# A change to a kernel

A Trainium2 kernel in raw Bass. Each change is traced through the code before it is run; then its result is given, and at the end why.

## The inputs

From the reference program:

~~~python
D_MODEL = 1024
BATCH = 1
SEQ = 512
DEPTH = 1
HEAD_DIM = D_MODEL // 16
RET_HEADS = 8
NSA_HEADS = 8
NSA_KV_GROUPS = 2
HEADS_PER_GROUP = NSA_HEADS // NSA_KV_GROUPS
RET_WIDTH = RET_HEADS * HEAD_DIM
NSA_WIDTH = NSA_HEADS * HEAD_DIM
MIX_WIDTH = RET_WIDTH + NSA_WIDTH
KV_WIDTH = NSA_KV_GROUPS * HEAD_DIM
RET_CHUNK = 128
RET_ROPE_BASE = 10000.0
NSA_ROPE_BASE = 500000.0
ROPE_DIM = HEAD_DIM // 4
CMP_BLOCK = 32
CMP_STRIDE = 16
CMP_HIDDEN = 256
SLC_BLOCK = 64
SLC_TOPK = 16
WINDOW = 512
NSA_QBLK = 64
NEG = -1e30
BIG = 1e9
EPS = 1e-6
SPLITS = (RET_WIDTH, RET_WIDTH, RET_WIDTH, RET_WIDTH, NSA_WIDTH, 6 * KV_WIDTH, 3 * NSA_HEADS, NSA_WIDTH)
PROJ_WIDTH = sum(SPLITS)
CHUNK = 64
HEAD_DIM_2 = 64
H_SB = 8
H_CH = 8
W_SB = H_SB * HEAD_DIM_2
W_CH = H_CH * HEAD_DIM_2
MIX_WIDTH_2 = W_SB + W_CH
LOOKBACK = 8
BAND = (LOOKBACK + 1) * CHUNK
REL_CLIP = 128
Q_BLOCK = 128
D_FF = 2816
PLE_DIM = 256
NEG_INF = -1e30
_drawn_inputs = setup_inputs
def setup_inputs(seed=0):
    out = dict(first_inputs(seed))
    for name, value in second_inputs(seed + 1).items():
        if name != "x":
            out[name + "_2"] = value
    return out
def setup_inputs(seed=0):
    import zlib
    import numpy as np
    out = dict(_drawn_inputs(seed))
    spreads = {}
    factors = {'g_post': 2.729,
     'cmp_pe_k': 8.0,
     'cmp_w1_k': 2.773,
     'cmp_w2_k': 2.838,
     'cmp_pe_v': 4.865,
     'rel_bias_2': 8.0,
     'g_ffn2_pre_2': 2.855,
     'g_ffn2_post_2': 4.161}
    for name, (base, spread) in spreads.items():
        noise = np.random.default_rng([zlib.crc32(name.encode()), seed]).standard_normal(out[name].shape)
        drawn = base * np.exp(spread * noise) if base else spread * noise
        out[name] = __import__('jax').numpy.asarray(drawn.astype(out[name].dtype))
    for name, factor in factors.items():
        out[name] = (out[name] * factor).astype(out[name].dtype)
    return out
~~~

## The kernel

This version passes the check below. Parts that the changes do not touch are left out, as marked.

~~~python
from contextlib import ExitStack
import numpy as np
import concourse.bass as bass
from concourse import mybir
P = 128
SEQ = 512
DM = 1024
KT = DM // P
TT = SEQ // P
HD = 64
NH = 8
FF = 2816
# ... lines 13 to 31 left out
D_P1, D_P2, D_F1, D_D1, D_P5, D_P6, D_F2, D_D2, D_PP, D_PG = 0, 32, 40, 84, 108, 132, 140, 184, 208, 210
# ... lines 33 to 42 left out
def build(nc, a):
    with ExitStack() as ctx:
        base = nc.sbuf_base
        base = (base + 63) // 64 * 64
        KB = 1024
        OFF_X = base
        OFF_U = OFF_X + 16 * KB
# ... lines 50 to 59 left out
        UL = at("UL", OFF_U + 16 * KB, [P, KT, SEQ], F32R)
# ... lines 61 to 78 left out
        MRH, MRL = hb("MRH", 0, [P, 4, SEQ], F32R), hb("MRL", 8, [P, 4, SEQ], F32R)
# ... lines 80 to 88 left out
        KPH, KPL = hb("KPH", 48, [P, 4, P], F32R), hb("KPL", 50, [P, 4, P], F32R)
        SCT = at("SCT", OFF_U + 4 * KB, [P, 2, SEQ])
        HIDT = hb("HIDT", 62, [P, 2, 2, 62])
        SCB = at("SCB", OFF_U, [P, TT, NH, 32])
        QAH, QAL = hb("QAH", 0, [P, 4, SEQ], F32R), hb("QAL", 8, [P, 4, SEQ], F32R)
        KAH, KAL = hb("KAH", 16, [P, 4, SEQ], F32R), hb("KAL", 24, [P, 4, SEQ], F32R)
        VAH, VAL = hb("VAH", 32, [P, 4, SEQ], F32R), hb("VAL", 40, [P, 4, SEQ], F32R)
        QBH, QBL = hb("QBH", 48, [P, 4, SEQ], F32R), hb("QBL", 56, [P, 4, SEQ], F32R)
        KBH, KBL = hb("KBH", 64, [P, 4, SEQ], F32R), hb("KBL", 72, [P, 4, SEQ], F32R)
        VBH, VBL = hb("VBH", 80, [P, 4, SEQ], F32R), hb("VBL", 88, [P, 4, SEQ], F32R)
        YA, YB = hb("YA", 0, [P, 4, SEQ]), hb("YB", 8, [P, 4, SEQ])
        SQA = hb("SQA", 16, [P, 4, SEQ])
        MBH, MBL = hb("MBH", 16, [P, 4, SEQ], F32R), hb("MBL", 24, [P, 4, SEQ], F32R)
        MAH = at("MAH", OFF_U, [P, 4, SEQ], F32R)
        MAL = at("MAL", OFF_U + 8 * KB, [P, 4, SEQ], F32R)
# ... lines 104 to 110 stand in the diff
        for n in range(2):
            KEPT[f"w{n}"] = tuple(at(f"KEPT_W{n}{part}", OFF_WH + (2 * n + part) * 4 * KB, [P, 1024], F32R) for part in range(2))
        TAIL_AT = ((0, 44), (3, 47), (6, 50), (9, 53), (12, 56), (16, 19), (22, 25), (28, 60))
        TAIL_H = [hb(f"TAIL_H{m}", kb, [P, TAIL], F32R) for m, (kb, _) in enumerate(TAIL_AT)]
        TAIL_L = [hb(f"TAIL_L{m}", kb, [P, TAIL], F32R) for m, (_, kb) in enumerate(TAIL_AT)]
        EP = hb("EP", 0, [P, KT, SEQ])
        YE = hb("YE", 32, [P, KT, SEQ])
        T = [at(f"T{n}", OFF_T + n * 2 * KB, [P, SEQ]) for n in range(12)]
        FC = [at(f"FC{n}", OFF_T + (4 + 2 * n) * 2 * KB, [P, 16, 2, NC]) for n in range(2)]
        AH = at("AH", OFF_WH, [P, 4, SEQ], F32R)
        AL = at("AL", OFF_WH + 8 * KB, [P, 4, SEQ], F32R)
        W_S = [at(f"W_S{n}", OFF_WH + (12 + 2 * n) * KB, [P, SEQ]) for n in range(2)]
        POSI = at("POSI", OFF_T + 11 * 2 * KB, [P, SEQ], I32)
        SQ = at("SQ", OFF_U + 16 * KB, [P, 2, SEQ])
        CROW = at("CROW", OFF_T + 4 * 2 * KB, [P, DM])
# ... lines 126 to 159 left out
        B = [nc.alloc_psum_tensor(f"B{n}", [P, SEQ], F32) for n in range(8)]
# ... lines 161 to 168 left out
        w_hi, w_lo, mm = sem("w_hi"), sem("w_lo"), sem("mm")
        class Chain:
            def __init__(self, eng, name):
                self.eng, self.sem, self.n = eng, sem(name), 0
            def done(self, ins):
# ... lines 174 to 183 left out
        def wait(eng, s, value):
            if value > 0:
                eng.wait_ge(*((s.sem, s.base + value) if isinstance(s, Event) else (s, value)))
        uses, last = {}, {}
        def use(phase, index, bank, event, value):
            uses[phase, index] = (bank, last.get(bank))
            last[bank] = (event, value)
        def plan_banks():
            n, gates = 0, 0
            for d in range(32):
                if P1_KIND[d] == ROT:
                    use("p1", d, n % 3, E["q_copy"], P1_ROT[d] + 1)
                elif P1_KIND[d] == GATE:
                    gates += 1
                    use("p1", d, n % 3, E["gates"], gates)
                elif P1_KIND[d] == CMP:
                    use("p1", d, n % 3, E["k_flat"], 8 * (d - 20 + 1))
                n += P1_KIND[d] != TOK
            for first, up, down, t, n0 in (("p2", "f1", "d1", 0, 0), ("p6", "f2", "d2", 4, FT)):
                if first == "p6":
# ... lines 204 to 210 stand in the diff
                for m in range(8):
                    use(down, m, DOWN_BANK[m], E["y_copy"], 8 * (t + 3) + SECOND_HALF.index(m) + 1)
            for m in range(8):
                use("pp", m, m % 4, E["ep"], m + 1)
            for n in range(16):
                use("pg", n, n % 4, E["pl_s"], n + 1)
        def mm3(out, lh, ll, rh, rl, start, stop, **kw):
            nc.tensor.matmul(out, lh, rh, start=start, stop=False, **kw)
            nc.tensor.matmul(out, lh, rl, start=False, stop=False, **kw)
            return nc.tensor.matmul(out, ll, rh, start=False, stop=stop, **kw)
        E = {n: Event(n) for n in (
            "silu_c converted ada_dot shift gain_cols x_sq angle sines x_stats x_ln x_rstd u_t u_hi u_lo "
            "y_copy y_sq y_sum y_st y_ln y_rstd y_t x_new nu_hi nu_lo n_sq n_sum n_st n_ln n_rstd half "
            "q_copy q_swap q_rot q_hi q_lo v_hi v_lo k_flat gates "
            "ret_s ret_p ret_hi ret_lo ret_pv gn_x gn_c gn_sq gn_g gn_v gn_ln gn_std gn_m gn_hi gn_lo "
# ... lines 226 to 230 left out
        pl_y, at_x, at_m, at_hi, at_lo = (Event(n) for n in "pl_y at_x at_m at_hi at_lo".split())
        f_g, f_s, f_u, f_h, f_hh, f_hl = (sem(n) for n in "f_g f_s f_u f_h f_hh f_hl".split())
        NSA = {n: Event("nsa_" + n) for n in "s max exp rec sc tr hi lo pv".split()}
        BAND = {n: Event("", NSA[n], 64) for n in "s max exp rec sc tr hi lo pv".split()}
        SBN = {n: Event("sbn_" + n) for n in "y sq sum st ln std m hi lo".split()}
        BDN = {n: Event("", SBN[n], {"y": 8, "st": 2, "sum": 2, "ln": 1, "std": 1}.get(n, 4)) for n in "y sq sum st ln std m hi lo".split()}
# ... lines 237 to 239 left out
        R_BANK = [B[3], B[4], B[5], B[6]]
# ... lines 241 to 256 left out
        def kept_weights(phase, m):
            return (TAIL_H[m], TAIL_L[m]) if phase in ("d1", "d2") else KEPT[KEPT_AT[phase][m]]
        PHASE_OF = {}
        for phase, d0 in (("p2", D_P2), ("d1", D_D1 + 16), ("p6", D_P6), ("d2", D_D2 + 16), ("pg", D_PG)):
            for m in range(8):
                PHASE_OF[d0 + m] = (phase, m)
# ... lines 263 to 274 left out
        def band_unit(h, i):
            L = (i + 1) * P
# ... lines 277 to 286 left out
        def _(sp):
            def load(d, slot):
                for d0 in (D_D1, D_D2):
                    if d0 <= d < d0 + 24:
                        part, m = divmod(d - d0, 8)
                        w = TAIL if part == 2 else 1024
                        sp.dma_start(RAW[:, slot, 0:w], a["stream"][d0 + 3 * m + part, :, 0:w]).then_inc(raw_here[slot], 16)
# ... lines 294 to 326 left out
        def _(pool):
# ... lines 328 to 343 left out
            pool.wait_ge(mm, D_P2)
            for kv in range(2):
                fetch(W1[:, kv, :, :], a["w1"][kv], w1_here)
# ... lines 347 to 349 left out
            scale_weights(NSA_UNITS, NSA)
# ... lines 351 to 386 left out
            pool.wait_ge(mm, D_P6)
            fetch(BIAS[:, :, :], a["bias"], bias_here)
            def drop_later(tile, done):
                done.mark(nc.gpsimd.affine_select(out=tile[:, 0:P], in_=tile[:, 0:P], pattern=[[1, P]],
# ... lines 391 to 404 left out
            scale_weights(BAND_UNITS, BAND)
            sum_heads(BDN)
# ... lines 407 to 418 left out
        def _(act):
# ... lines 420 to 426 left out
            def hi_of_weights(d):
                act.wait_ge(raw_here[d % SLOTS], 16 * (d // SLOTS + 1))
                if d in PHASE_OF:
                    phase, m = PHASE_OF[d]
                    hi = kept_weights(phase, m)[0]
                    if phase in ("d1", "d2"):
                        act.wait_ge(mm, d - m - (8 if m < 5 else 0))
                    f(hi[:, :], RAW[:, d % SLOTS, 0:hi.shape[1]], ACT.Copy).then_inc(w_hi, 1)
                else:
                    f(WH[:, d % SLOTS, :], RAW[:, d % SLOTS, :], ACT.Copy).then_inc(w_hi, 1)
# ... lines 437 to 440 left out
            def y_out(t, n, bank, Y, m=None):
                m = n if m is None else m
                y_square(t, n, bank[:, cols_of(t)])
                E["y_copy"].mark(f(Y[:, m, cols_of(t)], bank[:, cols_of(t)], ACT.Copy))
# ... lines 445 to 486 left out
            hi_of_weights(0)
# ... lines 488 to 491 left out
            hi_of_weights(1)
            hi_of_weights(2)
# ... lines 494 to 497 left out
            hi_of_weights(3)
            for d in range(32):
                if 4 <= d + 2 < 32:
                    hi_of_weights(d + 2)
# ... lines 502 to 508 left out
                bank = B[uses["p1", d][0]] if kind != TOK else None
# ... lines 510 to 526 left out
            for m in range(25):
                if 1 <= m < 17:
                    L = SEQ - P * ((m - 1) % 4)
# ... lines 530 to 568 left out
            def softmax_pairs(units, tag, ahead):
                N = len(units) // 2
                for m in range(N + 6):
# ... lines 572 to 579 left out
                    if m < N:
                        for s in range(2):
                            u = 2 * m + s
                            L, S = units[u]["L"], S_RING[u % 8]
                            wait(act, tag["max"], u + 1)
                            if units[u]["bias"] is None:
                                wait(act, tag["tr"], u - 7)
                                src, scale = S_BANK[u % 4], 1.0
                            else:
                                src, scale = S, -1.0
                            tag["exp"].mark(f(S[:, 0:L], src[:, 0:L], ACT.Exp, scale=scale,
                                              bias=NMAX[:, u % 8:u % 8 + 1], accum_out=SUMS[:, u % 8:u % 8 + 1]))
            def nsa_ahead(m):
                if m >= 12 and (m - 12) % 8 == 0:
                    j = (m - 12) // 8
                    for s in range(2):
                        wait(act, NSA["pv"], 16 * j + 15 + s)
                        wait(act, at_lo, (j // 2) * (1 + s))
                        at_x.mark(f(T[10 + s][pair_rows(j), :], B[s][0:HD, :], ACT.Copy))
                if m in (21, 37):
# ... lines 600 to 614 stand in the diff
                for m in range(8):
                    act.wait_ge(mm, d0 + m + 1)
                    if m == 0:
                        hi_of_weights(up)
                        hi_of_weights(up + 1)
                    elif m < 3:
                        hi_of_weights(up + m + 1)
                    y_out(t + 1, m, B[uses[phase, 8 + m][0]], Y_H)
                    for k in ((), (), (0,), (1, 2), (3, 4), (5, 6), (7,), ())[m]:
                        next_hi(t, k, scale)
                y_rms(t + 1)
            def mlp_up(d0, n0, t, scale):
                for k in range(KT):
                    next_hi(t, k, scale)
                    if k == 3:
# ... lines 630 to 632 left out
                for j in range(4):
                    if j >= 2:
                        hi_of_weights(d0 + j + 2)
# ... lines 636 to 641 left out
                c4 = d0 // 4
# ... lines 643 to 653 left out
            def mlp_down(d0, t, scale):
                table_set(EXP_LN_SET)
                for c in range(16):
                    hi_of_weights(d0 + c + 2)
# ... lines 658 to 660 left out
                for m in range(8):
                    if m + 2 < 8:
                        hi_of_weights(d0 + 16 + m + 2)
                    wait(act, E["half"], 4 * t + m + 1)
                    y_out(t, m, B[DOWN_BANK[m]], Y_U)
                hi_of_weights(d0 + 24)
                for n, m in enumerate(SECOND_HALF):
                    act.wait_ge(mm, d0 + 16 + n + 1)
# ... lines 669 to 671 left out
                    if n == 1:
                        hi_of_weights(d0 + 25)
                    for k in ((), (), (0,), (1, 2), (3,), (4, 5), (6,), (7,))[n]:
                        next_hi(t, k, scale)
                    if scale is None and n in (2, 4):
                        hi_of_weights(D_PG + n // 2 - 1)
            project_out("p2", D_P2, 0, VECS[:, V_F1PRE:V_F1PRE + 8], D_F1)
# ... lines 679 to 681 left out
            hi_of_weights(D_P5 + 2)
            for k in range(KT):
                next_hi(3, k, VECS[:, V_MPRE:V_MPRE + 8])
                if k == 1:
                    hi_of_weights(D_P5 + 3)
# ... lines 687 to 690 left out
            for c in range(24):
                d = D_P5 + c
                if 2 <= c < 22:
                    hi_of_weights(d + 2)
# ... lines 695 to 705 left out
            def head_out(tag, h, Y, done, count):
                p = h // 2
                wait(act, done, count)
# ... lines 709 to 712 left out
            def heads_rstd(tag, bank, tile):
                wait(act, tag["st"], 2)
                tag["ln"].mark(f(tile[:, :], bank[:, :], ACT.Ln, scale=1.0 / SEQ, bias=EPS))
                wait(act, tag["ln"], 1)
                tag["std"].mark(f(tile[:, :], tile[:, :], ACT.Exp, scale=-0.5))
            def heads_hi(tag, p, tiles, MH):
                wait(act, tag["m"], p + 1)
                tag["hi"].mark(f(MH[:, p, :], tiles[p % 2][:, :], ACT.Copy))
            table_set(EXP_LN_SET)
            for n in range(32 + 6):
                if 4 <= n < 36:
                    u = n - 4
                    L = P * (u % 4 + 1)
# ... lines 726 to 728 left out
                if 5 <= n < 37:
                    u = n - 5
                    L = P * (u % 4 + 1)
# ... lines 732 to 734 left out
                if n < 32:
                    L = P * (n % 4 + 1)
                    z = Z_RING[n % 4][:, 0:L]
                    wait(act, E["sb_m"], n + 1)
                    chain.done(f(z, z, ACT.Exp))
# ... lines 740 to 746 left out
                    E["sb_sph"].mark(f(SPH[:, o:o + L], SP_RING[u % 4][:, 0:L], ACT.Copy))
                if n >= 12 and n % 4 == 0:
                    h = (n - 12) // 4
                    if h < 7:
                        head_out(SBN, h, YA, E["sb_pv"], 4 * h + 4)
            head_out(SBN, 7, YA, E["sb_pv"], 32)
            def band_ahead(m):
                if m == 1:
                    heads_rstd(SBN, B[7], T[11])
                if m in (4, 6, 8, 10):
                    heads_hi(SBN, (m - 4) // 2, T[2:4], MAH)
                if m >= 8 and m % 4 == 0:
                    p = (m - 8) // 4
                    for s in range(2):
# ... lines 761 to 769 stand in the diff
            mlp_up(D_F2, 22, 5, VEC2[:, V2_F2PRE:V2_F2PRE + 8])
            mlp_down(D_D2, 6, None)
            for m in range(KT + 2):
                if m < KT:
                    if m % 4 == 3:
                        act.wait_ge(mm, D_PP + m // 4 + 1)
                    else:
                        wait(act, E["pp"], m - m // 4 + 1)
                    E["ep"].mark(f(EP[:, m, :], B[uses["pp", m][0]][:, :], ACT.Copy))
                if m == 1:
                    y_rms(7)
                if m >= 2:
                    next_hi(7, m - 2, None)
                if m in (4, 6, 8):
                    hi_of_weights(D_PG + m // 2)
            for n in range(17):
# ... lines 786 to 789 left out
                if n < 16:
                    m, t = n % 8, 8 + n // 8
                    if n < 3:
                        hi_of_weights(D_PG + 5 + n)
                    if n < 8:
                        wait(act, E["half"], 32 + n + 1)
# ... lines 796 to 798 left out
                    E["pl_s"].mark(f(T[m % 2][:, cols_of(t)], B[uses["pg", n][0]][:, cols_of(t)], ACT.Sigmoid))
# ... lines 800 to 805 left out
        def _(dve):
# ... lines 807 to 809 left out
            def lo_of_weights(d):
                dve.wait_ge(w_hi, d + 1)
                if d in PHASE_OF:
                    hi, lo = kept_weights(*PHASE_OF[d])
                    tt(lo[:, :], RAW[:, d % SLOTS, 0:hi.shape[1]], hi[:, :], ALU.subtract).then_inc(w_lo, 1)
                else:
                    tt(WL[:, d % SLOTS, :], RAW[:, d % SLOTS, :], WH[:, d % SLOTS, :], ALU.subtract).then_inc(w_lo, 1)
            def next_u(t, n, Y, gain, scale, last_stage=False):
# ... lines 818 to 825 left out
                if n >= 2 and not last_stage:
                    k = n - 2
                    wait(dve, E["nu_hi"], 8 * t + k + 1)
                    if scale is None:
                        E["nu_lo"].mark(tt(UL[:, k, h], X[:, k, h], UH[:, k, h], ALU.subtract))
                    else:
                        E["nu_lo"].mark(stt(UL[:, k, h], X[:, k, h], scale[:, k:k + 1], UH[:, k, h], ALU.mult, ALU.subtract))
            dve.wait_ge(pos_here, 16 * 2)
            chain.done(v.tensor_copy(T[10][:, :], POSI[:, :]))
            def reduced(r, q):
                chain.done(ts(q, r, 1.0 / TWO_PI, ROUND, ALU.mult, ALU.add))
                chain.done(ts(q, q, ROUND, None, ALU.subtract))
                for part in TWO_PI_PARTS:
                    chain.done(stt(r, q, -part, r, ALU.mult, ALU.add))
                E["angle"].mark(ts(r, r, PI, -PI, ALU.min, ALU.max))
            chain.done(ts(T[8][:, :], T[10][:, :], COLS[:, 0:1], None, ALU.mult))
            chain.done(ts(T[3][:, :], T[10][:, :], COLS[:, 1:2], None, ALU.mult))
# ... lines 843 to 848 left out
            def modulation(first, end):
                for m in range(first, end):
# ... lines 851 to 855 left out
                ins = tt(MOD[:, first:end], DOTS[:, first:end], VECS[:, V_BADA + first:V_BADA + end], ALU.add)
                E["shift"].mark(ins) if end <= KT else chain.done(ins)
            def u_low(k):
                wait(dve, E["u_hi"], k + 1)
                E["u_lo"].mark(stt(UL[:, k, :], X[:, k, :], MOD[:, k:k + 1], UH[:, k, :], ALU.add, ALU.subtract))
# ... lines 861 to 864 left out
            lo_of_weights(0)
# ... lines 866 to 869 left out
            for n in range(4):
# ... lines 871 to 873 left out
                if n == 0:
                    lo_of_weights(1)
                    lo_of_weights(2)
                u_low(2 * n)
                u_low(2 * n + 1)
            lo_of_weights(3)
            def finish_tables(n):
                wait(dve, E["sines"], 2 * n + 2)
                ts(T[2 * n + 1][:, :], T[2 * n + 1][:, :], COLS[:, 2:3], None, ALU.mult)
                chain.done(tt(T[2 * n][:, :], T[2 * n][:, :], T[2 * n][:, :], ALU.mult))
                chain.done(ts(T[2 * n][:, :], T[2 * n][:, :], -2.0, 1.0, ALU.mult, ALU.add))
            finish_tables(0)
            for d in range(32):
                if 4 <= d + 2 < 32:
                    lo_of_weights(d + 2)
# ... lines 889 to 897 left out
                if kind == CMP:
                    dve.wait_ge(mm, d + 1)
                    kv = d - 20
                    bank = B[uses["p1", d][0]]
# ... lines 902 to 918 left out
                if d in ROT_DONE:
# ... lines 920 to 924 left out
                    chain.done(tt(T[11][:, :], B[3][:, :], S[:, :], ALU.mult))
# ... lines 926 to 928 left out
            def compressed_keys_values():
                wait(dve, E["cmp_kv"], 1)
                for g in range(2):
                    rows = slice(64 * g, 64 * g + 64)
                    tt(KCF[rows, 1, 0:NC], B[6][rows, g * NC:(g + 1) * NC], T[2][rows, NC:SEQ:16], ALU.mult)
                    chain.done(tt(KCF[rows, 2, 0:NC], B[6][rows, 64 + g * NC:64 + (g + 1) * NC], T[3][rows, NC:SEQ:16], ALU.mult))
                    chain.done(tt(KCF[rows, 0, 0:NC], KCF[rows, 1, 0:NC], KCF[rows, 2, 0:NC], ALU.add))
# ... lines 936 to 947 left out
            for m in range(26):
# ... lines 949 to 952 left out
                if m < 16:
                    L = SEQ - P * (m % 4)
# ... lines 955 to 959 left out
                if 1 <= m < 17:
                    L = SEQ - P * ((m - 1) % 4)
# ... lines 962 to 969 left out
                if m == 17:
# ... lines 971 to 973 left out
                    chain.done(v.memset(HV4[:, :, :, :, :], 0.0))
                    for KP in (KPH, KPL):
                        chain.done(v.tensor_copy(KP[:, :, :], BD[:, :, :, :].rearrange("p g j e -> p (g j e)").rearrange("p (j c) -> p j c", j=4)))
# ... lines 977 to 981 left out
                if 13 <= m <= 25 and (m - 13) % 4 == 0:
                    p = (m - 13) // 4
                    wait(dve, E["gn_hi"], p + 1)
                    E["gn_lo"].mark(tt(MRL[:, p, :], GM[:, p, :], MRH[:, p, :], ALU.subtract))
# ... lines 986 to 991 left out
            chain.done(ins)
            mx, sm = STAT[:, 0:4, :], STAT[:, 4:8, :]
            chain.done(v.tensor_reduce(mx, SCB[:, :, :, :], AX.X, ALU.max))
            E["cmp_sub"].mark(tt(SCB[:, :, :, :], SCB[:, :, :, :], mx.unsqueeze(3).broadcast_to([P, TT, NH, 32]), ALU.subtract))
            wait(dve, E["cmp_exp"], 1)
            chain.done(v.tensor_reduce(sm, SCB[:, :, :, :], AX.X, ALU.add))
            chain.done(tt(SCB[:, :, :, :], SCB[:, :, :, :], over_heads(1, NH), ALU.mult))
            chain.done(v.reciprocal(sm, sm))
            chain.done(tt(sm, sm, GLS[:, :, 0:24:3], ALU.mult))
            E["cmp_p"].mark(tt(SCB[:, :, :, :], SCB[:, :, :, :], sm.unsqueeze(3).broadcast_to([P, TT, NH, 32]), ALU.mult))
            def softmax_pairs(units, tag, ahead):
                N = len(units) // 2
                for m in range(N + 6):
# ... lines 1005 to 1017 left out
                    if 3 <= m < N + 3:
                        for s in range(2):
# ... lines 1020 to 1022 left out
                            tag["lo"].mark(tt(AL2[:, u % 4, 0:(i + 1) * P], PT_BANK[s][:, 0:(i + 1) * P],
                                              AH2[:, u % 4, 0:(i + 1) * P], ALU.subtract))
                    if 1 <= m < N + 1:
                        for s in range(2):
                            u = 2 * (m - 1) + s
                            wait(dve, tag["exp"], u + 1)
                            tag["rec"].mark(v.reciprocal(RECS[:, u % 8:u % 8 + 1], SUMS[:, u % 8:u % 8 + 1]))
            def nsa_ahead(m):
                if m in (20, 36):
                    for s in range(2):
                        p = m // 36 + 2 * s
                        wait(dve, at_x, 4 * (m // 36) + 3 + s)
                        at_m.mark(tt(T[10 + s][:, :], T[10 + s][:, :], RG[:, 1, p, :], ALU.mult))
                if m in (21, 37):
                    for s in range(2):
# ... lines 1038 to 1049 stand in the diff
                wait(dve, E["y_rstd"], t + 1)
                for n in range(KT + 2):
                    next_u(t, n, Y_H, gain, scale)
                    if n < 8 and n % 2 == 0:
                        lo_of_weights(up + n // 2)
                wait(dve, E["y_rstd"], t + 2)
                for n in range(KT + 2):
                    next_u(t + 1, n, Y_H, gain, scale)
                wait(dve, E["n_rstd"], t + 2)
            def mlp_up(d0, n0):
                for j in range(4):
                    if j >= 2:
                        lo_of_weights(d0 + j + 2)
                    at_n = n0 + j // 2 + 1
                    dve.wait_ge(mm, d0 + j + 1)
# ... lines 1065 to 1074 left out
                with dve.Fori(1, 11) as i:
                    for j in range(4):
                        nxt = (j + 2) % 4
                        dve.wait_ge(w_hi, i * 4 + (d0 + j + 3))
                        tt(WL[:, nxt, :], RAW[:, nxt, :], WH[:, nxt, :], ALU.subtract).then_inc(w_lo, 1)
                        at_n = n0 + j // 2 + 1
                        dve.wait_ge(mm, i * 4 + (d0 + j + 1))
# ... lines 1082 to 1091 left out
            def mlp_down(d0, t, gain, scale):
                for c in range(22):
                    lo_of_weights(d0 + c + 2)
# ... lines 1095 to 1097 left out
                lo_of_weights(d0 + 24)
                wait(dve, E["y_rstd"], t + 1)
                for n in range(KT + 2):
                    next_u(t, n, Y_U, gain, scale)
                    if n == 2:
                        lo_of_weights(d0 + 25)
                    if scale is None and n in (4, 6):
                        lo_of_weights(D_PG + n // 2 - 2)
            wait(dve, E["gate_cols"], 1)
            project_out(D_P2, 0, GC, VECS[:, V_F1PRE:V_F1PRE + 8], D_F1)
            mlp_up(D_F1, 0)
            chain.done(ts(SC[:, :], VECS[:, V_F1POST:V_F1POST + 8], 0.5, None, ALU.mult))
            mlp_down(D_D1, 2, SC, VECS[:, V_MPRE:V_MPRE + 8])
            wait(dve, E["y_rstd"], 4)
            lo_of_weights(D_P5 + 2)
            for n in range(KT + 2):
                next_u(3, n, Y_U, SC, VECS[:, V_MPRE:V_MPRE + 8])
                if n == 3:
                    lo_of_weights(D_P5 + 3)
            wait(dve, E["n_rstd"], 4)
            n = 0
            for c in range(24):
                d = D_P5 + c
                if 2 <= c < 22:
                    lo_of_weights(d + 2)
# ... lines 1123 to 1133 left out
                else:
                    dve.wait_ge(mm, d + 1)
                    wait(dve, E["p5_lo"], n - 1)
                    q = stt(T[n % 2][:, :], B[uses["p5", n][0]][:, :], P5_SCALE[n], T[6][:, :], ALU.mult, ALU.mult)
# ... lines 1138 to 1141 left out
            for n in range(32 + 8):
                if n < 32:
                    L = P * (n % 4 + 1)
# ... lines 1145 to 1147 left out
                if 1 <= n < 33:
                    u = n - 1
                    L = P * (u % 4 + 1)
# ... lines 1151 to 1159 left out
                if 6 <= n < 38:
                    u = n - 6
                    L = P * (u % 4 + 1)
                    wait(dve, E["sb_hi"], u + 1)
                    E["sb_lo"].mark(tt(AL[:, u % 4, 0:L], P_RING[u % 4][:, 0:L], AH[:, u % 4, 0:L], ALU.subtract))
            def heads_scaled(tag, p, Y, gain, tile, tiles):
                wait(dve, tag["lo"], p - 1)
                tag["m"].mark(stt(tiles[p % 2][:, :], Y[:, p, :], VEC2[:, gain + p:gain + p + 1], tile[:, :], ALU.mult, ALU.mult))
            def heads_lo(tag, p, tiles, MH, ML):
                wait(dve, tag["hi"], p + 1)
                tag["lo"].mark(tt(ML[:, p, :], tiles[p % 2][:, :], MH[:, p, :], ALU.subtract))
            def band_ahead(m):
                if m in (3, 5, 7, 9):
                    wait(dve, SBN["std"], 1)
                    heads_scaled(SBN, (m - 3) // 2, YA, V2_SB, T[11], T[2:4])
                if m in (4, 6, 8, 10):
# ... lines 1176 to 1184 stand in the diff
                    heads_scaled(BDN, p, YB, V2_BAND, T[10], T[4:6])
                if p >= 1:
                    heads_lo(BDN, p - 1, T[4:6], MBH, MBL)
            project_out(D_P6, 4, VECS[:, V_MPOST:V_MPOST + 8], VEC2[:, V2_F2PRE:V2_F2PRE + 8], D_F2)
            mlp_up(D_F2, 22)
            chain.done(ts(SC[:, :], VEC2[:, V2_F2POST:V2_F2POST + 8], 0.5, None, ALU.mult))
            mlp_down(D_D2, 6, SC, None)
            wait(dve, E["y_rstd"], 8)
            for n in range(KT + 2):
                next_u(7, n, Y_U, SC, None)
                if n in (3, 5, 7):
                    lo_of_weights(D_PG + n // 2 + 1)
            PLE_GAIN = VEC2[:, V2_PLE:V2_PLE + 8]
            for n in range(16):
                m, h = n % 8, cols_of(n // 8)
                if n < 3:
                    lo_of_weights(D_PG + 5 + n)
# ... lines 1202 to 1213 left out
        def _(pe):
# ... lines 1215 to 1218 left out
            def y_stats(t):
                h = cols_of(t)
                wait(pe, E["y_sum"], 6 * t + 6)
                if t in (3, 7):
                    wait(pe, E["y_copy"], 8 * t + 8)
# ... lines 1224 to 1237 left out
            def bank_of(phase, n):
                bank, freed = uses[phase, n]
                if freed is not None:
                    wait(pe, *freed)
                return B[bank]
            def feature_chunk(d, out, uh, ul):
                pe.wait_ge(w_lo, d + 1)
                for k in range(KT):
                    ins = mm3(out[:, :], wtile(WH, d, k), wtile(WL, d, k), uh(k), ul(k), k == 0, k == KT - 1)
                ins.then_inc(mm, 1)
            def first_chunks(n):
                pe.wait_ge(w_lo, 1)
                keep_clock(20, WH[:, 0, 0:SEQ], B[7])
                for k in range(KT):
                    wait(pe, E["u_lo"], k + 1)
                    for d in range(n):
                        if k == 0:
                            pe.wait_ge(w_lo, d + 1)
                        ins = mm3(bank_of("p1", d)[:, :], wtile(WH, d, k), wtile(WL, d, k), UH[:, k, :], UL[:, k, :],
# ... lines 1257 to 1267 stand in the diff
                        between()
                    ks = slice(k * P, (k + 1) * P)
                    ins = mm3(out[:, h], hi[:, ks], lo[:, ks], uh(k)[:, h], ul(k)[:, h], k == 0, k == KT - 1)
                if done is mm:
                    ins.then_inc(mm, 1)
                elif done is not None:
                    done.mark(ins)
            def u_ready(t):
                return lambda k: wait(pe, E["nu_lo"], 8 * t + k + 1)
            def token_chunk(d, q, N):
                pe.wait_ge(w_lo, d + 1)
                for kk in range(2):
                    k = 2 * q + kk
                    for t in range(TT):
                        cols = slice(t * P, (t + 1) * P)
                        ins = mm3(B[4 + t][:, 0:N], UH[:, k, cols], UL[:, k, cols], wtile(WH, d, kk, N), wtile(WL, d, kk, N),
                                  k == 0, k == KT - 1)
                ins.then_inc(mm, 1)
            u_in = (lambda k: UH[:, k, :]), (lambda k: UL[:, k, :])
# ... lines 1287 to 1289 left out
            for d in range(32):
# ... lines 1291 to 1298 left out
                else:
                    out = bank_of("p1", d)
# ... lines 1301 to 1334 left out
            for m in range(22):
                if m < 16:
# ... lines 1337 to 1339 left out
                    done = score_pair([R_BANK[(2 * m + s) % 4][:, 0:L] for s in range(2)],
                                      [(KRH[pair_rows(s), p, cols], KRL[pair_rows(s), p, cols]) for s in range(2)],
                                      [(QRH[pair_rows(s), p, kj * P:], QRL[pair_rows(s), p, kj * P:]) for s in range(2)], True)
                    for ins in done:
                        E["ret_s"].mark(ins)
                if 2 <= m < 18:
                    p, kj = divmod(m - 2, 4)
                    L = SEQ - P * kj
# ... lines 1348 to 1389 left out
            def softmax_pairs(units, tag, ahead, first):
                N = len(units) // 2
                for m in range(N + 4):
                    ahead(m)
                    if m < N:
                        pair = units[2 * m:2 * m + 2]
                        L = pair[0]["L"]
                        outs = [S_BANK[(2 * m + s) % 4] for s in range(2)]
                        wait(pe, tag["max" if pair[0]["bias"] is not None else "exp"], 2 * m - 2)
# ... lines 1399 to 1401 left out
                    if 3 <= m < N + 3:
                        for s in range(2):
                            u = 2 * (m - 3) + s
                            wait(pe, tag["sc"], u + 1)
                            wait(pe, tag["lo"], u - 1)
# ... lines 1407 to 1410 left out
                    if m >= 4:
                        for s in range(2):
# ... lines 1413 to 1415 left out
                            started = first(m - 4, s)
                            wait(pe, tag["lo"], u + 1)
# ... lines 1418 to 1422 left out
                if m == 2:
                    wait(pe, E["cmp_p"], 1)
                    wait(pe, E["cmp_bd"], 8)
                    for g in range(2):
                        for i in range(TT):
                            ins = nc.tensor.transpose(PT_BANK[g][:, i * P:(i + 1) * P], SCB[:, i, 4 * g:4 * g + 4, :], IDENT)
                    E["cmp_t"].mark(ins)
                if m == 3:
                    wait(pe, E["cmp_tc"], 2)
                    wait(pe, E["gn_x"], 8)
            def nsa_first(m, s):
                if m % 8 == 0:
                    wait(pe, at_x, 2 * (m // 8 - 1) + s + 1)
                    mat(B[s][0:HD, :], BD[:, s, m // 8, :], PTC[:, s, :], start=True, stop=False, skip_group_check=True)
                return True
# ... lines 1438 to 1446 stand in the diff
            def mlp_up(phase, d0, n0, t):
                for j in range(4):
                    between = None
                    if j == 0:
                        between = lambda: y_stats(t + 1)
                    half_chunk(d0 + j, bank_of(phase, j), *u_in, t, None, between=between,
                               ready=u_ready(t) if j == 0 else None)
                n_stats(t)
                for j in range(4):
                    half_chunk(d0 + j, B[j], *u_in, t + 1, mm, ready=u_ready(t + 1) if j == 0 else None)
                    if j == 1:
                        n_stats(t + 1)
                with pe.Fori(1, 11) as i:
                    for j in range(4):
                        pe.wait_ge(w_lo, i * 4 + (d0 + j + 1))
                        pe.wait_ge((f_g, f_u)[j % 2], i * 2 + (n0 + j // 2 - 1))
                        for k in range(KT):
                            ins = mm3(B[j][:, :], wtile(WH, j, k), wtile(WL, j, k), UH[:, k, :], UL[:, k, :], k == 0, k == KT - 1)
                        ins.then_inc(mm, 1)
            def mlp_down(phase, d0, t, hidden):
                wait(pe, E["y_rstd"], t)
                wait(pe, E["n_rstd"], t)
                for part in range(2):
                    for m in range(8):
                        d = d0 + 8 * part + m
                        pe.wait_ge(w_lo, d + 1)
                        out = bank_of(phase, m) if part == 0 else B[DOWN_BANK[m]]
# ... lines 1474 to 1476 left out
                            ins = mm3(out[:, :], wtile(WH, d, k), wtile(WL, d, k), HH[:, 8 * part + k, :], HL[:, 8 * part + k, :],
                                      part == 0 and k == 0, False, skip_group_check=True)
                        ins.then_inc(mm, 1)
                pe.wait_ge(f_hl, hidden + FT)
                for n in range(16):
                    m, h = SECOND_HALF[n - 8] if n >= 8 else n, cols_of(n // 8)
                    hi, lo = kept_weights(phase, m)
                    pe.wait_ge(w_lo, d0 + 16 + m + 1)
                    if n >= 8:
                        wait(pe, E["y_copy"], 8 * t + m + 1)
                    for k in range(FT - 16):
                        ks = slice(k * P, (k + 1) * P)
                        if n == 9 and k == 5:
                            wait(pe, E["y_copy"], 8 * t + 9)
                            y_stats(t)
# ... lines 1492 to 1501 stand in the diff
                half_chunk(D_P5 + j, bank_of("p5", j), *u_in, 2, None, ready=u_ready(2) if j == 0 else None,
                           between=(lambda: y_stats(3)) if j == 0 else None)
            n_stats(2)
            for j in range(4):
                half_chunk(D_P5 + j, B[j], *u_in, 3, mm, ready=u_ready(3) if j == 0 else None)
                if j == 1:
                    n_stats(3)
            n = 4
            for c in range(4, 24):
                d = D_P5 + c
                if P5_KIND[c] == TOK:
                    if c == 8:
                        wait(pe, E["rt"], 1)
                    if c == 20:
                        wait(pe, E["p5_vlo"], 4)
                    token_chunk(d, c % 4, 512)
                else:
                    out = bank_of("p5", n)
# ... lines 1520 to 1526 left out
            def heads_stats(tag, bank):
                wait(pe, tag["sum"], 2)
                tag["st"].mark(mat(bank[:, :], ONES, SQA[:, 2, :], start=True, stop=False))
                wait(pe, tag["sq"], 4)
                tag["st"].mark(mat(bank[:, :], ONES, SQA[:, 3, :], start=False, stop=True))
            for n in range(32 + 7):
# ... lines 1533 to 1535 left out
                if n < 32:
                    h, kj = n // 4, 3 - n % 4
                    rows, cols = pair_rows(h), slice(kj * P, (kj + 1) * P)
                    L = SEQ - P * kj
# ... lines 1540 to 1544 left out
                if 3 <= n < 35:
                    u = n - 3
                    h, kj = u // 4, 3 - u % 4
                    L = SEQ - P * kj
# ... lines 1549 to 1559 left out
                    o = slice(h * HD, (h + 1) * HD)
                    wait(pe, E["sb_lo"], u + 1)
                    wait(pe, SBN["y"], h - 1)
                    E["sb_pv"].mark(mm3(B[h % 2][0:HD, kj * P:], VAH[:, kj, o], VAL[:, kj, o],
                                        AH[:, u % 4, 0:SEQ - P * kj], AL[:, u % 4, 0:SEQ - P * kj], kj == 3, kj == 0,
                                        skip_group_check=True))
            wait(pe, E["sb_p"], 32)
            def band_ahead(m):
                if m == 1:
                    heads_stats(SBN, B[7])
                if m == 3:
                    wait(pe, SBN["ln"], 1)
            def band_first(m, s):
                if m % 4 == 0:
                    wait(pe, BDN["y"], 2 * (m // 4 - 1) + s + 1) if m else wait(pe, SBN["y"], 7 + s)
# ... lines 1575 to 1586 stand in the diff
            for c in range(2):
                d = D_PP + c
                pe.wait_ge(w_lo, d + 1)
                for m in range(4 * c, 4 * c + 4):
                    out = bank_of("pp", m)
                    for k in range(2):
                        n = 2 * (m % 4) + k
                        ins = mm3(out[:, :], wtile(WH, d, n), wtile(WL, d, n), PTH[:, k, :], PTL[:, k, :], k == 0, k == 1)
                    ins.then_inc(mm, 1) if m % 4 == 3 else E["pp"].mark(ins)
                    if m == 1:
                        y_stats(7)
            for n in range(16):
                m = n % 8
                half_chunk(D_PG + m, bank_of("pg", n), *u_in, 6 + n // 8, E["half"] if n < 8 else mm,
                           ready=u_ready(6 + n // 8) if m == 0 else None,
                           between=(lambda: y_stats(8)) if n == 8 else None)
            y_stats(9)
def constants():
# ... lines 1605 to 1616 left out
    inv = lambda base, half: np.power(np.float32(base), -np.arange(half, dtype=np.float32) / half)
# ... lines 1618 to 1625 left out
    decay = np.where(q >= k, np.exp(np.maximum(q - k, 0) * log_g), 0.0) * SCALE
# ... lines 1627 to 1640 left out
def layout(inp):
    w_in, w_in2 = inp["w_in"][0], inp["w_in_2"][0]
    pair = np.r_[0:8, 16:40, 8:16, 40:64]
    heads = lambda first, order, perm: np.concatenate([first + HD * h + perm for h in order])
# ... lines 1645 to 1669 left out
    return {
# ... lines 1671 to 1678 left out
        "w1": np.stack([inp[n][0].reshape(16, P, HID).transpose(1, 0, 2) for n in ("cmp_w1_k", "cmp_w1_v")]),
# ... lines 1680 to 1696 left out
~~~

## The check

Each version is built for the chip and then run in the instruction-level simulator with its race detector on. The run must end, and the outputs must be finite and agree with the reference within bounds. A version can fail by a data race, a semaphore race, a deadlock, NaN or inf, wrong values, a read of memory that it has not written, or a refusal by the build. The simulator fills memory that was never written with NaN and refuses most reads of bytes that still belong to an earlier tile.

## Change 1, to the kernel above

~~~diff
--- before.py
+++ after.py
@@ -104,7 +104,7 @@
         BIAS = at("BIAS", OFF_U + 16 * KB, [P, NH, SEQ])
         SPH = at("SPH", OFF_U, [P, 2048], F32R)
         SPL = at("SPL", OFF_U + 8 * KB, [P, 2048], F32R)
-        KEPT_AT = {"p2": (16, 24, 32, 40, 64, 72, 80, 88), "p6": ("w0", "w1", 0, 8, 32, 40, 64, 72),
+        KEPT_AT = {"p2": (16, 24, 64, 72, 80, 32, 40, 88), "p6": ("w0", 64, 72, "w1", 0, 8, 32, 40),
                    "pg": (88, 64, 16, 24, 48, 56, 72, 80)}
         KEPT = {kb: (hb(f"KEPT_H{kb}", kb, [P, 1024], F32R), hb(f"KEPT_L{kb}", kb + 4, [P, 1024], F32R))
                 for kb in (0, 8, 16, 24, 32, 40, 48, 56, 64, 72, 80, 88)}
@@ -204,7 +204,7 @@
                     for n in range(16):
                         use("p5", n, n % 4, E["p5_q"], n + 1)
                 for n in range(16):
-                    use(first, n, n % 4, E["y_copy"], 8 * t + n + 1)
+                    use(first, n, (n + 2) % 4, E["y_copy"], 8 * t + n + 1)
                 for j in range(4):
                     use(up, j, j, None, 0)
                     last[j] = ((f_g, f_u)[j % 2], n0 + FT)
@@ -600,15 +600,17 @@
                     for s in range(2):
                         wait(act, at_m, 2 * (m // 37) + s + 1)
                         at_hi.mark(f(UH[:, 4 + m // 37 + 2 * s, :], T[10 + s][:, :], ACT.Copy))
-                if m == 33:
-                    hi_of_weights(32)
-                    hi_of_weights(33)
+                if m in (29, 31):
+                    hi_of_weights(D_P2 + (m - 29) // 2)
+                if m == 35:
+                    hi_of_weights(D_P2 + 2)
+                    hi_of_weights(D_P2 + 3)
             softmax_pairs(NSA_UNITS, NSA, nsa_ahead)
             def project_out(phase, d0, t, scale, up):
                 table_set(EXP_LN_SET)
                 for m in range(8):
-                    if m + 2 < 8:
-                        hi_of_weights(d0 + m + 2)
+                    if m + 4 < 8:
+                        hi_of_weights(d0 + m + 4)
                     wait(act, E["half"], 4 * t + m + 1)
                     y_out(t, m, B[uses[phase, m][0]], Y_H)
                 y_rms(t)
@@ -761,9 +763,12 @@
                         head_out(BDN, 2 * p + s, YB, BAND["pv"], 8 * p + 7 + s)
                 if m == 16:
                     hi_of_weights(D_P6)
+                if m == 19:
+                    hi_of_weights(D_P6 + 1)
+                    hi_of_weights(D_P6 + 2)
             softmax_pairs(BAND_UNITS, BAND, band_ahead)
-            heads_rstd(BDN, B[3], T[10])
-            hi_of_weights(D_P6 + 1)
+            hi_of_weights(D_P6 + 3)
+            heads_rstd(BDN, B[6], T[10])
             for p in range(4):
                 heads_hi(BDN, p, T[4:6], MBH)
             project_out("p6", D_P6, 4, VEC2[:, V2_F2PRE:V2_F2PRE + 8], D_F2)
@@ -1038,12 +1043,13 @@
                         p = m // 37 + 2 * s
                         wait(dve, at_hi, 2 * (m // 37) + s + 1)
                         at_lo.mark(tt(UL[:, 4 + p, :], T[10 + s][:, :], UH[:, 4 + p, :], ALU.subtract))
-                if m == 34:
-                    lo_of_weights(32)
-                    lo_of_weights(33)
+                if m in (30, 32):
+                    lo_of_weights(D_P2 + (m - 30) // 2)
+                if m in (35, 37):
+                    lo_of_weights(D_P2 + 2 + (m - 35) // 2)
             softmax_pairs(NSA_UNITS, NSA, nsa_ahead)
             def project_out(d0, t, gain, scale, up):
-                for m in range(2, 8):
+                for m in range(4, 8):
                     lo_of_weights(d0 + m)
                 if t == 0:
                     dve.wait_ge(x_again, 32)
@@ -1176,9 +1182,12 @@
                     heads_lo(SBN, (m - 4) // 2, T[2:4], MAH, MAL)
                 if m == 17:
                     lo_of_weights(D_P6)
+                if m == 19:
+                    lo_of_weights(D_P6 + 1)
+                    lo_of_weights(D_P6 + 2)
             dve.wait_ge(bias_here, 16)
             softmax_pairs(BAND_UNITS, BAND, band_ahead)
-            lo_of_weights(D_P6 + 1)
+            lo_of_weights(D_P6 + 3)
             wait(dve, BDN["std"], 1)
             for p in range(5):
                 if p < 4:
@@ -1257,11 +1266,11 @@
                                   k == 0, k == KT - 1)
                         if k == KT - 1:
                             ins.then_inc(mm, 1)
-            def half_chunk(d, out, uh, ul, t, done, ready=None, between=None):
+            def half_chunk(d, out, uh, ul, t, done, ready=None, between=None, tiles=range(KT)):
                 h = cols_of(t)
                 hi, lo = kept_weights(*PHASE_OF[d]) if d in PHASE_OF else (WH[:, d % SLOTS, :], WL[:, d % SLOTS, :])
                 pe.wait_ge(w_lo, d + 1)
-                for k in range(KT):
+                for k in tiles:
                     if ready is not None:
                         ready(k)
                     if between is not None and k == 5:
@@ -1438,9 +1447,15 @@
             wait(pe, E["gn_ln"], 4)
             wait(pe, E["cmp_sc"], 2)
             softmax_pairs(NSA_UNITS, NSA, nsa_ahead, nsa_first)
-            def project_out(phase, d0, t, uh, ul, first=None):
-                for m in range(8):
-                    half_chunk(d0 + m, bank_of(phase, m), uh, ul, t, E["half"], ready=first if m == 0 else None)
+            def project_out(phase, d0, t, uh, ul, bank_free, then, ready):
+                for m in range(4):
+                    bank_free(m)
+                    half_chunk(d0 + m, bank_of(phase, m), uh, ul, t, None, tiles=range(4))
+                then()
+                for m in range(4):
+                    half_chunk(d0 + m, B[uses[phase, m][0]], uh, ul, t, E["half"], ready=ready if m == 0 else None, tiles=range(4, KT))
+                for m in range(4, 8):
+                    half_chunk(d0 + m, bank_of(phase, m), uh, ul, t, E["half"])
                 for m in range(8):
                     half_chunk(d0 + m, bank_of(phase, 8 + m), uh, ul, t + 1, mm,
                                between=(lambda: y_stats(t)) if m == 0 else None)
@@ -1492,10 +1507,12 @@
                         ins = mm3(B[DOWN_BANK[m]][:, h], hi[:, ks], lo[:, ks], HH[:, 16 + k, h], HL[:, 16 + k, h],
                                   False, k == FT - 17, skip_group_check=True)
                     E["half"].mark(ins) if n < 8 else ins.then_inc(mm, 1)
-            wait(pe, at_lo, 4)
             wait(pe, E["gn_lo"], 4)
             project_out("p2", D_P2, 0, lambda k: MRH[:, k, :] if k < 4 else UH[:, k, :],
-                        lambda k: MRL[:, k, :] if k < 4 else UL[:, k, :])
+                        lambda k: MRL[:, k, :] if k < 4 else UL[:, k, :],
+                        bank_free=lambda m: wait(pe, NSA["exp"], 62) if m < 2 else wait(pe, at_x, 5 + m),
+                        then=lambda: None,
+                        ready=lambda k: wait(pe, at_lo, {4: 1, 5: 3, 6: 3, 7: 4}[k]))
             mlp_up("f1", D_F1, 0, 0)
             mlp_down("d1", D_D1, 2, 0)
             for j in range(4):
@@ -1575,12 +1592,11 @@
                 return False
             pe.wait_ge(bias_here, 16)
             softmax_pairs(BAND_UNITS, BAND, band_ahead, band_first)
-            heads_stats(BDN, B[3])
             wait(pe, SBN["lo"], 4)
-            wait(pe, BDN["std"], 1)
-            wait(pe, BDN["y"], 8)
             project_out("p6", D_P6, 4, lambda k: (MAH if k < 4 else MBH)[:, k % 4, :], lambda k: (MAL if k < 4 else MBL)[:, k % 4, :],
-                        first=lambda k: None if k < 4 else wait(pe, BDN["lo"], k - 3))
+                        bank_free=lambda m: wait(pe, BAND["max"], 30) if m < 2 else wait(pe, BDN["y"], 5 + m),
+                        then=lambda: heads_stats(BDN, B[6]),
+                        ready=lambda k: wait(pe, BDN["lo"], k - 3))
             mlp_up("f2", D_F2, FT, 4)
             mlp_down("d2", D_D2, 6, FT)
             wait(pe, E["pt_lo"], 1)
~~~

### Trace

1. The diff, hunk by hunk.
 - `KEPT_AT`: p2 becomes (16, 24, 64, 72, 80, 32, 40, 88); p6 becomes ("w0", 64, 72, "w1", 0, 8, 32, 40). These are SBUF homes of kept weights, H at kb and L at kb+4.
 - `plan_banks`: p2/p6 chunk n uses bank `(n + 2) % 4`.
 - ACT `nsa_ahead`: hi of 32, 33 at m=29, 31; 34, 35 at m=35. `project_out` converts m+4.
 - ACT `band_ahead`: D_P6+1, +2 at m=19; +3 after the loop; `heads_rstd` reads B[6].
 - DVE: lo of 32, 33 at m=30, 32; 34, 35 at m=35, 37; the loop starts at 4. Band: +1, +2 at m=19, +3 after.
 - PE: `half_chunk` gains `tiles`; `project_out` is split into k 0-3 for chunks 0-3, `then`, k 4-7, then chunks 4-7. The p2 and p6 waits are replaced; `heads_stats(BDN, B[6])` moves into `then`.

2. Order of the conversions. w_hi and w_lo are counters, and `lo_of_weights(d)` waits `w_hi >= d+1`. ACT in p2: 32 (m=29), 33 (m=31), 34 and 35 (m=35), then 36..39 in `project_out`: ascending. DVE: 32 (30), 33 (32), 34 (35), 35 (37), then 36..39: ascending. NSA loop length is N+6; BAND starts at offset 64 in NSA counters, so 64 units, N=32 and m runs to 37. So m=37 exists. For p6, BAND_UNITS: band y marks number 8 and head_out at m=8+4p with p up to 3, so m reaches at least 20; `BAND["max"]` 30 suggests 32 units, N=16, m to 21. m=19 exists. The order D_P6, +1, +2, +3, then +4..+7 holds on both engines. Later conversions follow in `project_out`'s second half at `up`, unchanged.

3. Does raw-slot recycling allow four chunks to be early? RAW[d % SLOTS] is refilled by SP; its wait is left out. ACT's `raw_here` wait guards the read. Whether SP's refill of the slot waits on w_lo is unseen, but the conversion of chunk d itself waits only for its load. Before d=32, loads up to 35 require slots of 28..31 (for SLOTS 4) to have been converted, which happened in p1. No cycle appears. RAW for D_P6+3 needs D_P6-1 converted in p5, likewise done.

4. p2 homes in time. Old order converted 32, 33 (16, 24) at m=33 and the rest (32, 40, 64, 72, ...) after NSA. Now 34 (64, 68) and 35 (72, 76) are written at ACT m=35 and DVE m=35, 37, while NSA tails still run, and 32, 33 (16..31 KiB) at m=29..32. What occupies hb 16..31 and 64..79 then? Among the visible hb names are KPH 48, KPL 50, HIDT 62 (2*2*62*4 = 992 bytes, inside 62..63), MRH 0, MRL 8. The NSA operand names (queries, keys, values) are left out. KRH/QRH belong to retention, finished by about m=18 of that loop. Old 16 and 24 were already converted at m=33 during NSA, so that region was free of NSA operands there, unless units had ended by then: PE at m=33 scores nothing (m<32), and pv runs to m=35.

5. Question: is 16..31 still read at m=29 by PE scores (m<32 issues scores at 2m, 2m+1)? ACT at m=29 has waited `max` of u for exp through pair 28; PE scores of pairs 29..31 may still be pending when hi 32 is written. If NSA queries or keys lived at 16..31, this is an unordered write. The locations of the operands are not printed. KPH is the compressed key area at 48, first written at m=17 of the retention loop. The change's p2 order keeps 16, 24 first and moves 64, 72, 80 ahead of 32, 40: this fits 32..47 being the NSA operands needed to the end, and 16, 24, 64, 72, 80 being dead or nearly so. Lines that decide are left out; nothing printed contradicts it.

6. Old p2 had 32 and 40 third and fourth, written after ACT's softmax loop by m=0 and 1 of `project_out`. Now homes 32 and 40 are chunks 5 and 6, converted at m=1 and m=2, after `E["half"]` waits of m=0. ACT `hi_of_weights(37)` comes after `wait(act, E["half"], 1)`; half 1 is marked by PE after all NSA work, so that is safer than before. Chunk 4 at 80 and 36 is converted before half 1: formerly 80 was at index 6. ACT at that point has passed `softmax_pairs`, with exp of all units and the last at_x (m=36, pv 63, 64 waited), so PE has finished pv. Ordered.

7. Banks for p2. Chunks 0..3 go to banks 2, 3, 0, 1. `bank_of("p2", m)` waits at most for the last user's event from p1, whose wait is old; NSA uses are not in `last`, hence `bank_free`. For m<2, banks 2 and 3: what does NSA keep there? pv accumulates into B[s] for s=0, 1, so B[0], B[1] are pv banks. S_BANK has four, PT_BANK two: eight banks in all, so B[2], B[3] are S or PT banks. The wait `NSA["exp"] >= 62` fits S banks: the last unit on S_BANK[u%4] is u=60..63. exp 62 means units 0..61 done, releasing S_BANK[0] and [1] (units 60, 61). If S_BANK[0:2] are B[2], B[3], this closes. S_BANK is left out. For p6, `BAND["max"]` 30 releases units 28, 29 = S_BANK[0], [1], consistent: with bias, max's step reads the bank into S. The two waits agree with S_BANK = B[2], B[3], ... PE's own writes into S_BANK are in queue order and earlier.

8. Does ACT's exp read src from S_BANK for units without bias? Yes, `src = S_BANK[u % 4]`, and DVE's `max` read of the same unit precedes exp (ACT waits `max` u+1). So exp 62 covers both. Band units with bias: DVE reads the bank, and exp reads S. `max` u+1 is marked on the tensor after the bank read. 30 covers units 0..29. Closed as far as printed.

9. m=2, 3 use B[0], B[1], with `at_x` 5+m = 7, 8. at_x is marked at m=12, 20, 28, 36, s=0, 1: total 8; number 7 is the copy of B[0] for j=3, number 8 of B[1]. Exact. Chunk 2 → (2+2)%4 = 0, chunk 3 → 1. Good. For p6, BDN["y"] 7 and 8: head_out marks y per head, p=3, s=0, 1 → 7, 8. head 6 from B[0], head 7 from B[1] (band_first's wait of `2*(m//4-1)+s+1` agrees). But does head_out read the bank elsewhere, such as a square into `sq`? Lines 709-712 are left out. Formerly PE waited `BDN["y"]` 8 and `BDN["std"]`. SBN uses the same: B[h%2] is rewritten after `SBN["y"]` h-1. So y is the last read.

10. Deadlock question: PE waits at_x 8 from ACT m=36, which needs at_lo: `wait(act, at_lo, (j//2)*(1+s))` for j=3 gives 1 and 2, s=0 → 1, s=1 → 2. at_lo marks: m=21 gives 1, 2; m=37 gives 3, 4. Fine. at_hi at m=37 on ACT needs at_m. ACT hi 35 at m=35 needs raw only. DVE m=37 at_lo and lo 35: `lo_of_weights(35)` waits w_hi 36, from ACT m=35. DVE m=35 lo 34 waits w_hi 35, the same. DVE m=30 lo 32 waits w_hi 33 from ACT m=29: before that, ACT at m=29 depends on DVE `max` for earlier pairs. ACT m=29 `exp` follows or precedes ahead within m, but only needs DVE max of pair ≤29, issued before m=30's ahead or at m≤29. Fine. For band at m=19, hi 1, 2 precede lo 1, 2: DVE waits w_hi; ACT at m=19 needs DVE outputs no later than its m=18 units. Holds.

11. PE p2 reads. k 0-3 of chunks 0-3 read MRH/MRL under `wait gn_lo 4`. k 4-7 read UH[4+p]. `ready` map: k=4 → p=0, at_lo 1; p=m//37+2s. m=21: s=0 p=0 (mark 1), s=1 p=2 (mark 2); m=37: p=1 (mark 3), p=3 (mark 4). k=4 → 1; k=5 → p=1 → 3; k=6 → p=2 → 2, given 3, more than needed; k=7 → 4. Correct. `ready` runs only for m=0; later chunks follow in PE order. Chunks 4..7 without ready also follow.

12. Accumulation over the split: start at k==0, stop at k==7, in different half_chunk calls. B[2], B[3], B[0], B[1] have one open group each, and each writes only `h`, columns cols_of(t). Between the halves, p6 runs `then` = heads_stats(BDN, B[6]) in a separate bank, so first_mm there does not clear bits of banks 0-3. Chunk 0 of t and chunk 4 share bank 2: chunk 4 starts after chunk 0's group closed, with `bank_of` waiting y_copy 8t+1. y_copy follows y_square on ACT, which reads the bank too; ACT queue order covers it. Chunks 4..7: y_copy 1..4, one per m, marked in order. ACT's m-th wait is half 4t+m+1; marks are in the order m=0..3, then 4..7. Is 4t correct? p2 t=0: 0; d1 t=2: 8; p6 t=4: 16; d2: 24; pg `32 + n + 1`. Eight per phase, so 4t is the base. Good.

13. Deadlock of PE w_lo 36 in the first pass: chunk 3 needs lo 35 at DVE m=37, which needs at_hi from ACT m=37, at_m from DVE m=36, at_x from ACT m=36, pv 64 from PE m=35 — all PE work issued before. DVE m=37's other waits are not on half. Chunk 4 lo needs ACT hi(36) before `half` 1: hi(36) is issued at m=0 ahead of the wait. ACT at m=3 does hi(39) before waiting half 4. Fine. DVE lo 36..39 precedes y_rstd waits. ACT hi 37 waits half 1, no dependency on w_lo 38. Fine.

14. After the chunk 0-7 pass, second-half banks: index 8+m → bank (10+m)%4 = (m+2)%4; freed by y_copy of chunk 4+m. ACT reads `uses[phase, 8+m][0]`: consistent. Then `up` j uses bank j with last event. Chunk 12..15 occupy banks 2, 3, 0, 1: y_copy 8t+15 for bank 0, 8t+16 for bank 1, 8t+13 and 14 for banks 2, 3. So up j=0 must wait y_copy 15 and `use(up, j, j, None, 0)` records it; `last` carries that. In mlp_up, y_stats(t+1) is called at k=5 of j=0, needs y_sum; ACT y_copy continues independent of that. The second up half uses B[j], later. Does u_ready(t) for up require anything of the other half? next_u(t) on DVE needs y_rstd t+1 from y_stats(t), called inside chunk 8. Unchanged.

15. y_stats bank: which bank do y_stats use? Left out; it is called at chunk 8 k=5 as before, with B0-3 live as before. n_stats the same.

16. B[6] for BDN stats. Formerly B[3], now p6 chunk 1's bank, so a move was required. Is B[6] free after the band loop? The eight banks: 0, 1 pv; S_BANK from 2; PT_BANK two; SBN statistics use B[7] at m=1 of the band loop, read by ACT `heads_rstd(SBN, B[7], ...)`. PE waits `SBN["ln"]` at m==3, the m when PE first transposes (3 ≤ m, into PT), so B[7] is a PT bank, and B[6] is probably the other, with S_BANK = B[2..5]. heads_stats(BDN, B[6]) writes after the last transposes. Readers of PT_BANK[0]: ACT `hi` copies and DVE `lo` subtracts. PE pv of the final pair waits `tag["lo"] u+1` for every unit through 31, and the lo op is the last reader, itself behind hi. So PE has waited lo 32 before `heads_stats`. Ordered.

17. The BDN stats operands: SQA[:, 2/3] waits `sum` 2 and `sq` 4 in BDN. Pool's sum_heads(BDN) depends on sq from ACT. ACT's head_out at m=20 marks sq before the loop ends; ACT hi(D_P6+3) follows and needs only raw data. Then ACT heads_rstd waits `st` 2 from PE, which needs chunks 0..3 first, needing w_lo D_P6+4: DVE lo(+3) after its loop, before `std`. ACT hi(+3) is issued before heads_rstd. No cycle here; hi(+3) after heads_rstd would have closed one.

18. BDN events are offset: st base 2, sum 2, ln 1, std 1, y 8, lo 4. PE `wait BDN["lo"], k-3` for k=4..7 gives 1..4. Formerly the same. Removed `BDN["std"]` wait guarded B[3] reuse as stats bank; next writer of B[6] after stats is y_stats or mlp/down banks, after BDN lo 4 was waited, which follows std. Good. Removed `BDN["y"]` 8 is replaced by 7 and 8.

19. p6 homes in time: old ("w0","w1",0,8,32,40,64,72); +1 was "w1", converted after the band loop. New +1 at 64 and +2 at 72 are written at ACT m=19, DVE m=19; +3 "w1" after the loop; +4 = 0, +5 = 8. hb 64..79 holds KBH/KBL (64, [P,4,512] f32 = 8 KiB each): band keys. Are band scores finished at ACT m=19? N=16: PE scores end at m=15. ACT's wait for max of pair 15 comes at m=15, before m=19, so `max` 32 is observed, implying all score matmuls done. hi of +1, +2 at 64 and 72 and the lo at 68, 76 on DVE, which itself did the max: ordered. QB 48..63 is untouched; VB 80..95 untouched. Good.

20. "w0" is OFF_WH+0..8 KiB and "w1" OFF_WH+8..16: AH at OFF_WH 8 KiB, AL at +8 KiB, and W_S at +12, +14. AH2/AL2 in softmax_pairs are probably views there or elsewhere; "w0" (already D_P6 at m=16) was used during band, so they lie elsewhere or W_S conflicts only in w1. "w1" is written after ACT's loop, same place as before. DVE too. Fine.

21. +4 → home 0 (H 0..3, L 4..7): YA at 0..7; +5 → 8: YB at 8..15. Old: indices 2, 3, converted in `project_out` m=0, 1, after heads_hi on ACT. Now +4 → 0 at ACT m=0 before half 17, +5 → 8 at m=1. YA readers: heads_scaled(SBN) long done; Y_H is the y_out target, left out. YB readers: DVE heads_scaled(BDN) p=0..3; ACT heads_hi p=3 waits m 4, so these YB reads are done. DVE lo follows. Homes 32, 40 (VA regions dead). MBH/MBL at 16..31 untouched.

22. Y_H: is it on 0..15 or 48..? Old p6 kept 0, 8, 32, 40, 64, 72 live for both halves, and the new set is the same, as is p2's. Live time ends identically with the second half, so Y_H does not overlap. But the SQA at 16..23 and YB... stats read SQA[2], [3] at 20..23 KiB; MBH at 16..23 is written by ACT heads_hi after std, after the stats. Fine, in the former order too. T[10] for stats rows is unchanged.

23. MAH (OFF_U 0..15) is now read by PE earlier than before, under `SBN["lo"] 4` retained. p2's early MRH read under `gn_lo` 4 retained. But mid-trip: p2 homes at m=29..37 versus NSA operands remains step 5. In p2 home 64..79 is written at m=35, when ACT has taken exp of pair 31 (m=31), so all scores are done; only pv operands (values) matter. Homes 16, 24 at m=29, 31 are earlier, when scores of pairs 29..31 may still be pending. Home 16 at m=29 is therefore the sole unguarded-looking write; the split (16, 24 early; 64, 72 after all scores) suits query/key data at 64..79 and dead retention data at 16..31.

24. Weighing. Counters, bank rotation, accumulation split and order of conversions close on printed lines. The riskiest new access is `hi_of_weights(D_P2)` into 16 KiB at m=29, whose tenants lie in left-out lines and cannot be closed from the print; next is B[2]/B[3] reuse, closed by `NSA["exp"], 62` and `BAND["max"], 30` if S_BANK starts at B[2], which the spare use of B[6], B[7] supports. The forecast is a pass, with a race as the main alternative.

Verdict before the run: it passes the check (chance of passing: 77 in 100).

### Result

The version failed with a data race.

~~~text
RaceCondition: Single-core race (core 0)
READ(KEPT_W10_140) without proper synchronization with prior op WRITE(WH_56) which is Activation instruction #912, but this READ is only synchronized with Activation instructions through #905.
Prior Instruction I-3287 : ACT Activation wait:S[raw_here2]>=576 out=[dt.float32r@WH_56_set+2048:[[4096, 128], [1, 1024]]] in=[dt.float32@RAW_55_set+2048:[[4096, 128], [1, 1024]], 0, 1, 0] func=ActivationFunctionType.Copy  update:S[w_hi]++1
Current Instruction I-12441 :  PE Matmult wait:S[w_lo]>=136 out=[dt.float32@B1_set+256:[[512, 128], [1, 256]]] in=[dt.float32r@MAH_109_set+256:[[2048, 128], [1, 256]], dt.float32r@KEPT_W10_140_set:[[1024, 128], [1, 128]]] start_tensor_calc=True stop_tensor_calc=False tile_size=(128, 128) tile_position=(0, 0) 
~~~

## Trying a fix

The READ is PE's: `w_lo` >= 136 makes it chunk 135, D_P6+3, writing columns from 256 of B1, so its second half, with KEPT_W10 as weights. The WRITE is ACT's: slot 2, `raw_here2` >= 576 = 16*36, so chunk 142 = D_F2+2. WH slot 2 lies at OFF_WH + 8 KiB, on the high part of "w1"; slot 3 lies on its low part. ACT writes slot 2 at m=1 after `mm` >= d0+2 and slot 3 at m=2 after d0+3. The new p6 row of `KEPT_AT` moved "w1" from chunk 1 to chunk 3, whose last read is counted only by d0+4. A repair that keeps it there must hold both writes until then. Moving "w1" back would instead convert it at m=19, inside the band loop, beside tenants not all printed.

~~~diff
--- before.py
+++ after.py
@@ -620,6 +620,6 @@
                         hi_of_weights(up)
                         hi_of_weights(up + 1)
-                    elif m < 3:
-                        hi_of_weights(up + m + 1)
+                    elif m in (3, 4):
+                        hi_of_weights(up + m - 1)
                     y_out(t + 1, m, B[uses[phase, 8 + m][0]], Y_H)
                     for k in ((), (), (0,), (1, 2), (3, 4), (5, 6), (7,), ())[m]:
~~~

At m=3 ACT has waited for `mm` >= d0+4, so both parts of "w1" are dead before slots 2 and 3 are written; "w0" stays covered by d0+1. Conversion order is unchanged. DVE asks for the low parts after its steps n=4 and n=6; ACT supplies the high parts before the `next_hi` calls of m=3 and m=4, so no cycle appears. Left-out lines of `next_u`, or a later race hidden so far, remain the risk. Chance of passing: 88 in 100.

The patched version passed the check.

The run confirms that the delay removes the race, and it shows no deadlock; the patched version was not run on a chip. It cures the fault and keeps the whole change. It orders more than the fault needs: both conversions start two steps later in p2 too, whose homes hold no "w0" or "w1", and the second waits for d0+5 where d0+4 would do. The definition of `WH` is left out. The message shows that its slot 2 overlaps the high part of "w1"; that slot 3 lies on the low part follows if `WH` starts at OFF_WH, which is inferred.

## Why change 1 failed

One engine may rewrite a buffer that another reads only when a wait, direct or through a chain of waits, orders the write after the last read. The rule comes from the code's waits, and the message confirms it. Before the change "w1" belonged to chunk 1, so the wait for d0+2 at m=1 covered that read.

A chip could be harmed: the Trainium skill's page "Trainium Architecture — The Big Picture" says engines run in parallel and synchronize only through semaphores, and no printed wait ordered this pair.

The trace in hindsight. Step 22 went wrong at "Live time ends identically with the second half". The set of homes is indeed the same, but each chunk's home dies at its own second half, one `mm` increment at a time. Step 20 checked who occupied "w1" before its write ("same place as before") and never asked who writes it next.

The printed lines pointed to it, though the definitions of `WH` and `SLOTS` are left out: the offsets of `KEPT[f"w{n}"]`, the write to `WH[:, d % SLOTS, :]`, and the call of `hi_of_weights` for the next phase behind `act.wait_ge(mm, d0 + m + 1)`.

Step 23 left open a race on home 16 at m=29. The patched version keeps the same p2 homes and passed, so that suspicion was no fault in these runs. Its claim that home 16 was "the sole unguarded-looking write" was false, and step 24's forecast of a pass rested on that gap.

To carry over. When a change reorders which chunk owns a buffer, find the next writer of each home and the counter value it waits for. Check that this value is reached only after the new owner's last read, or that other waits order the write after it.
